# A change to a kernel

A Trainium2 kernel in Tile. Each change is traced through the code before it is run; then its result is given, and at the end why.

## The inputs

From the reference program:

~~~python
D_MODEL = 1024
BATCH = 1
SEQ = 256
DEPTH = 2
DEC_BATCH = 1
DEC_SEQ = 1024
PAST_LEN = 512
GRID_W = 64
HEAD_DIM = 64
MIX_WIDTH = D_MODEL
A_WIDTH = MIX_WIDTH // 2
A_HEADS = A_WIDTH // HEAD_DIM
B_WIDTH = MIX_WIDTH - A_WIDTH
POOL_WINDOWS = (2, 4, 8, 16)
B_GROUPS = len(POOL_WINDOWS)
B_GROUP_DIM = B_WIDTH // B_GROUPS
NA_ROWS = 8
NA_COLS = 16
NA_QCOLS = 16
NA_SPAN = NA_QCOLS + NA_COLS
C_HEADS = MIX_WIDTH // HEAD_DIM
C_KV_HEADS = 4
C_Q_WIDTH = C_HEADS * HEAD_DIM
C_KV_WIDTH = C_KV_HEADS * HEAD_DIM
C_WINDOW = 128
C_BLOCK = 128
FFN_HIDDEN = -(-8 * D_MODEL // (3 * 256)) * 256
N_AB_LAYERS = (DEPTH + 1) // 2
N_C_LAYERS = DEPTH // 2
ROPE_BASE = 10000.0
ROPE_AXIS_DIM = HEAD_DIM // 2
EPS = 1e-6
NEG_INF = -1e30
kernel_name = 'hybrid_diffusion_natten_pool_swa_step'
_drawn_inputs = setup_inputs
def setup_inputs(seed: int = 0) -> dict:
    key = jax.random.key(seed)
    ks = jax.random.split(key, 24)
    def nrm(k, shape, scale):
        return jax.random.normal(k, shape, jnp.float32) * scale
    return {
        'x_prompt': nrm(ks[0], (BATCH, SEQ, D_MODEL), 1.0),
        'x_sample': nrm(ks[1], (DEC_BATCH, DEC_SEQ, D_MODEL), 1.0),
        'cache_a_k': nrm(ks[2], (DEC_BATCH, N_AB_LAYERS, PAST_LEN, A_HEADS, HEAD_DIM), 1.0),
        'cache_a_v': nrm(ks[3], (DEC_BATCH, N_AB_LAYERS, PAST_LEN, A_HEADS, HEAD_DIM), 1.0),
        'cache_c_k': nrm(ks[4], (DEC_BATCH, N_C_LAYERS, PAST_LEN, C_KV_HEADS, HEAD_DIM), 1.0),
        'cache_c_v': nrm(ks[5], (DEC_BATCH, N_C_LAYERS, PAST_LEN, C_KV_HEADS, HEAD_DIM), 1.0),
        'c': nrm(ks[6], (DEC_BATCH, D_MODEL), 1.0),
        'c_ctx': nrm(ks[7], (D_MODEL,), 1.0),
        'w_mod': nrm(ks[8], (DEPTH, D_MODEL, 6 * D_MODEL), D_MODEL ** -0.5),
        'b_mod': nrm(ks[9], (DEPTH, 6 * D_MODEL), 0.02),
        'norm_mix': 1.0 + nrm(ks[10], (DEPTH, D_MODEL), 0.05),
        'norm_ffn': 1.0 + nrm(ks[11], (DEPTH, D_MODEL), 0.05),
        'w_in_ab': nrm(ks[12], (N_AB_LAYERS, D_MODEL, 3 * A_WIDTH + B_WIDTH), D_MODEL ** -0.5),
        'rpb_a': nrm(ks[13], (N_AB_LAYERS, A_HEADS, 2 * NA_ROWS - 1, 2 * NA_COLS - 1), 0.5),
        'w_pool': nrm(ks[14], (N_AB_LAYERS, B_GROUPS, B_GROUP_DIM, B_GROUP_DIM), B_GROUP_DIM ** -0.5),
        'pool_scale': 1.0 + nrm(ks[15], (N_AB_LAYERS, B_WIDTH), 0.05),
        'w_out_ab': nrm(ks[16], (N_AB_LAYERS, MIX_WIDTH, D_MODEL), MIX_WIDTH ** -0.5),
        'w_in_c': nrm(ks[17], (N_C_LAYERS, D_MODEL, C_Q_WIDTH + 2 * C_KV_WIDTH), D_MODEL ** -0.5),
        'sink_c': nrm(ks[18], (N_C_LAYERS, C_HEADS), 1.0),
        'w_out_c': nrm(ks[19], (N_C_LAYERS, C_Q_WIDTH, D_MODEL), C_Q_WIDTH ** -0.5),
        'w_gate_up': nrm(ks[20], (DEPTH, D_MODEL, 2 * FFN_HIDDEN), D_MODEL ** -0.5),
        'w_down': nrm(ks[21], (DEPTH, FFN_HIDDEN, D_MODEL), FFN_HIDDEN ** -0.5),
        'norm_final': 1.0 + nrm(ks[22], (D_MODEL,), 0.05),
    }
def setup_inputs(seed=0):
    import zlib
    import numpy as np
    out = dict(_drawn_inputs(seed))
    spreads = {}
    factors = {'rpb_a': 2.751, 'sink_c': 8.0}
    for name, (base, spread) in spreads.items():
        noise = np.random.default_rng([zlib.crc32(name.encode()), seed]).standard_normal(out[name].shape)
        drawn = base * np.exp(spread * noise) if base else spread * noise
        out[name] = jnp.asarray(drawn.astype(out[name].dtype))
    for name, factor in factors.items():
        out[name] = (out[name] * factor).astype(out[name].dtype)
    return out
~~~

## The kernel

This version passes the check below. Parts that the changes do not touch are left out, as marked.

~~~python
from contextlib import ExitStack
import numpy as np
import concourse.bass as bass
import concourse.tile as tile
from concourse import mybir
from concourse._compat import with_exitstack
F32 = mybir.dt.float32
F32R = mybir.dt.float32r
BF = mybir.dt.bfloat16
AF = mybir.ActivationFunctionType
OP = mybir.AluOpType
AX = mybir.AxisListType
PSUM = bass.MemoryType.PSUM
# ... lines 14 to 20 left out
HID = 2816
NHC = HID // 128
# ... lines 23 to 26 left out
SHIFT = 48
BIG = 3e38
NEG = -1e30
TB = [(0, 512), (512, 512), (1024, 256)]
# ... lines 31 to 37 left out
def mod_consts():
# ... lines 39 to 68 left out
    for g, w in enumerate(WINDOWS):
        tt = np.concatenate([np.arange(8), np.arange(PROMPT - 8, PROMPT)])
        n = np.clip(tt - w // 2 + w, 0, PROMPT) - np.clip(tt - w // 2, 0, PROMPT)
        cnt[g] = (1.0 / n).astype(np.float32).reshape(2, 8)
    return {"mask_a": mask_a.reshape(128, 6 * 384), "mask_c": mask_c, "rope": rope.reshape(128, 2 * LAT),
            "cnt": cnt.reshape(1, 64), "ident": np.eye(128, dtype=np.float32)}
def units(w):
    k, n = w.shape
    return w.reshape(k // 128, 128, n // 128, 128).transpose(2, 1, 0, 3).reshape(n // 128, 128, k)
def lay_out(x):
    f = {k: np.asarray(v) for k, v in x.items()}
    o = {}
    o["xt"] = np.concatenate([f["x_sample"][0].T, f["x_prompt"][0].T], 1).reshape(8, 128, TOK).transpose(1, 0, 2)
    o["kca"] = f["cache_a_k"][0, 0].reshape(PAST, 512).T
    o["vca"] = f["cache_a_v"][0, 0].reshape(4, 128, 512).transpose(1, 0, 2)
    o["kcc"] = f["cache_c_k"][0, 0].reshape(PAST, 256).T
    o["vcc"] = f["cache_c_v"][0, 0].reshape(4, 128, 256).transpose(1, 0, 2)
    o["cond"] = np.stack([f["c"][0], f["c_ctx"]], 0).reshape(2, 8, 128).transpose(2, 1, 0)
    o["w_mod"] = f["w_mod"].reshape(2, 8, 128, 12, 512).transpose(0, 3, 1, 2, 4)
    o["b_mod"] = f["b_mod"].reshape(2, 48, 128).transpose(2, 0, 1)
    o["norms"] = np.stack([f["norm_mix"][0], f["norm_ffn"][0], f["norm_mix"][1], f["norm_ffn"][1],
                           f["norm_final"]], 0).reshape(5, 8, 128).transpose(2, 0, 1)
    o["w_in_ab"] = units(f["w_in_ab"][0])
    o["w_out_ab"] = units(f["w_out_ab"][0])
    wc = f["w_in_c"][0]
    heads = np.array(HEADS).reshape(-1)
    o["w_in_c"] = units(np.concatenate([wc[:, :1024].reshape(D, CH, 64)[:, heads].reshape(D, 1024), wc[:, 1024:]], 1))
    o["w_out_c"] = units(f["w_out_c"][0].reshape(CH, 64, D)[heads].reshape(1024, D))
# ... lines 97 to 104 stand in the diff
    rp = np.zeros((AH, 23, 63), np.float32)
    rp[:, 4:19, 16:47] = f["rpb_a"][0]
    o["rpb"] = rp.reshape(4, 2, 23, 63).transpose(0, 2, 1, 3)
    o["sink"] = f["sink_c"][:, heads]
    o.update(mod_consts())
    return {k: np.ascontiguousarray(v) for k, v in o.items()}
@with_exitstack
def hybrid_step(ctx: ExitStack, tc: tile.TileContext, I: dict, O: list):
    nc = tc.nc
    pe, act, dve, pool, sp = nc.tensor, nc.scalar, nc.vector, nc.gpsimd, nc.sync
    ctx.enter_context(tc.manual_schedule())
    y_out, ak_out, av_out, ck_out, cv_out = O
    consts = ctx.enter_context(tc.tile_pool(name="consts", bufs=1))
    dr = ctx.enter_context(tc.tile_pool(name="dr", bufs=1, space=DRAM))
    rawp = ctx.enter_context(tc.tile_pool(name="raw", bufs=2))
    apool = ctx.enter_context(tc.tile_pool(name="apool", bufs=1))
    def open_pool(name, bufs=1, side=None, space=None):
        es = ExitStack()
        kw = dict(name=name, bufs=bufs, reuse_waits="tile")
        if side:
            kw["side"] = side
        if space is not None:
            kw["space"] = space
        p = es.enter_context(tc.tile_pool(**kw))
# ... lines 129 to 135 stand in the diff
    dve.memset(ones, 1.0)
    eps = consts.tile([128, 1], F32, name="eps")
    dve.memset(eps, EPS)
    cond_raw = consts.tile([128, 8, 2], F32, name="cond_raw")
    sp.dma_start(cond_raw, I["cond"])
# ... lines 141 to 143 left out
    act.activation(cond_raw, cond_raw, AF.Silu)
    dve.tensor_copy(cond[:, :, 0:2], cond_raw)
    bmod = consts.tile([128, 2, 48], F32, name="bmod")
    sp.dma_start(bmod, I["b_mod"])
    norms = consts.tile([128, 5, 8], F32, name="norms")
    sp.dma_start(norms, I["norms"])
    pscale = consts.tile([128, 4], F32, name="pscale")
    sinkt = consts.tile([128, CH], F32, name="sinkt")
    modv = consts.tile([128, 2, 48, 2], F32, name="modv")
    moda = consts.tile([128, 2, 2, 8, 2], F32, name="moda")
    shd = consts.tile([128, 2, 4], F32, name="shd")
    def slab(ti, j):
        p, n = apool if j == 0 or ti == 0 else bpool, TB[ti][1]
        pad = SHIFT if ti == 2 else 0
        t = p.tile([128, 8 * n + (64 if pad else 0)], F32R, name=f"A{ti}{j}")
        return t[:, pad:pad + 8 * n].rearrange("p (i c n) -> p i c n", i=2, c=4)
    class Acts:
        def __init__(self, ti):
            self.ti, self.t = ti, {}
# ... lines 163 to 168 left out
    class Background:
        def __init__(self):
            self.q = []
        def add(self, key, f, ready=0):
            self.q.append((key, ready, f))
        def space(self, key, n):
            for _ in range(n):
                self.add(key, lambda: None)
        def step(self, n=1, now=1 << 30):
            for _ in range(n):
                if not self.q or self.q[0][1] > now or self.q.pop(0)[2]():
                    return
        def need(self, key):
            while any(e[0] == key for e in self.q):
                self.q.pop(0)[2]()
        def flush(self):
            while self.q:
                self.q.pop(0)[2]()
    bg = Background()
    class Weights:
        def __init__(self, jobs, on_pool=()):
            self.on_pool, self.p, self.early, self.xraw, self.st = on_pool, None, None, None, None
            self.raws, self.units, self.hl, self.raw = [], [], {}, {}
            self.live = {"r": 0, "x": 0}
            pairs = [i for i, j in enumerate(jobs) if isinstance(j, tuple)]
            for i, j in enumerate(jobs):
                if not isinstance(j, tuple):
                    self.units.append(("u", len(self.raws)))
                    self.raws.append((j, "r"))
                elif i == pairs[0]:
                    r = []
# ... lines 200 to 206 stand in the diff
            self.load()
        def load(self):
            while self.nl < len(self.raws):
                ap, k = self.raws[self.nl]
                if self.live[k] == {"r": 2, "x": 1}[k] or (k == "x" and self.xraw is None):
                    return
                r = (rawp if k == "r" else self.xraw).tile([128, 1024], F32, name="wraw" if k == "r" else "wrawx")
                sp.dma_start(r, ap)
# ... lines 215 to 217 left out
        def free(self, r):
            self.raw.pop(r)
            self.live[self.raws[r][1]] -= 1
            self.load()
        def make(self):
# ... lines 223 to 227 left out
            if kind == "U":
                src = u
            elif kind == "A":
                src = self.st
                pool.tensor_tensor(src[:, 512:1024], u[:, 0:512], u[:, 512:1024], op=OP.add)
                pool.tensor_tensor(src[:, 0:512], g[:, 0:512], src[:, 512:1024], op=OP.subtract)
            elif kind == "B":
                pool.tensor_tensor(g[:, 0:512], g[:, 0:512], u[:, 0:512], op=OP.subtract)
                pool.tensor_tensor(g[:, 512:1024], g[:, 512:1024], self.st[:, 0:512], op=OP.add)
            if self.ns == 0 and self.early is not None:
                h = self.early.tile([128, 2, 1024], F32R, name="whl0")
            else:
                h = self.p.tile([128, 2, 1024], F32R, name="whl", bufs=4)
# ... lines 241 to 252 left out
        def take(self, n):
            i = self.pos
            self.pos += n
            self.split(i + n - 1)
            return [(j, self.hl.pop(j)) for j in range(i, i + n)]
        def done(self, i):
            self.split(i + 4)
    def dense_k(ps, w, A, ti, k):
        n = TB[ti][1]
        bg.need((ti, k))
        wh, wl = w[:, 0, 128 * k:128 * k + 128], w[:, 1, 128 * k:128 * k + 128]
        pe.matmul(ps[:, :n], wh, A[ti].part(0, k), start=(k == 0), stop=False)
        pe.matmul(ps[:, :n], wh, A[ti].part(1, k), start=False, stop=False)
        pe.matmul(ps[:, :n], wl, A[ti].part(0, k), start=False, stop=(k == 7))
    def dense(ps, w, A, ti):
        for k in range(8):
            dense_k(ps, w, A, ti, k)
    def mod_load(p, l, j, k, n, bufs):
        t = p.tile([128, n, 512], F32, name="wmod", bufs=bufs)
        sp.dma_start(t, I["w_mod"][l, j, k:k + n].rearrange("k p c -> p k c"))
        return t
    def mod_done(l, j, v):
        o = modv[:, l, 4 * j:4 * j + 4, :]
        dve.tensor_tensor(o, v, bmod[:, l, 4 * j:4 * j + 4, None].to_broadcast([128, 4, 2]), op=OP.add)
        six, half = j // 2, j % 2
        if six in (1, 4):
            k = six // 4
            g = norms[:, 2 * l + k, 4 * half:4 * half + 4, None].to_broadcast([128, 4, 2])
            dve.scalar_tensor_tensor(moda[:, l, k, 4 * half:4 * half + 4, :], o, 1.0, g, op0=OP.add, op1=OP.mult)
    def mod_now(l, j, ts):
        ps = ps_tile()
        for k in range(8):
            i = (0, 2, 1, 3)[k % 4]
            pe.matmul(ps[32 * i:32 * i + 32, :], cond[:, k, :], ts[k // 4][:, k % 4], start=(k < 4), stop=(k >= 4),
                      tile_position=(0, 32 * i))
        s = npool.tile([128, 512], F32, name="s2", bufs=3)
        act.activation(s, ps, AF.Copy)
        pt = ps_tile()
        for b in range(4):
            pe.transpose(pt[:, 128 * b:128 * b + 128], s[:, 128 * b:128 * b + 128], ident)
# ... lines 293 to 298 stand in the diff
            self.tiles = [(l, j, k) for l, j in jobs for k in range(8)]
            self.loaded, self.pos, self.nl = {}, 0, 0
            self.pending = []
            self.load(bufs)
        def load(self, upto):
# ... lines 304 to 306 left out
        def step(self):
            if self.pending:
                f = self.pending.pop(0)
                if f:
                    f()
                return True
            if self.pos >= len(self.tiles):
                return False
            l, j, k = self.tiles[self.pos]
            t = self.loaded.pop(self.pos)[:, 0]
            if k == 0:
                self.acc = [(self.sums or npool).tile([128, 512], F32, name="nacc", bufs=2) for _ in range(2)]
            for c, a in enumerate(self.acc):
                if k == 0:
                    dve.tensor_scalar(a, t, cond_raw[:, k, c:c + 1], 0.0, op0=OP.mult, op1=OP.add)
                else:
                    dve.scalar_tensor_tensor(a, t, cond_raw[:, k, c:c + 1], a, op0=OP.mult, op1=OP.add)
# ... lines 324 to 342 stand in the diff
    def mvec(l, six, k, c):
        return modv[:, l, 8 * six + k, c:c + 1]
    class Norm:
        def __init__(self, n):
            self.n = n
            self.acc = None
        def feed(self, xc, eng=pool):
            n = self.n
            if self.acc is None:
                self.acc = npool.tile([128, 512], F32, name="nacc", bufs=2)
                act.activation(self.acc[:, :n], xc, AF.Square)
            else:
                s = npool.tile([128, 512], F32, name="s2", bufs=3)
                act.activation(s[:, :n], xc, AF.Square)
                eng.tensor_tensor(self.acc[:, :n], self.acc[:, :n], s[:, :n], op=OP.add)
        def finish_a(self):
            nb = self.n // 128
            ps = ps_tile()
            for b in range(nb):
                pe.matmul(ps[:, b:b + 1], self.acc[:, 128 * b:128 * b + 128], ones[:, 0:1], start=True, stop=True)
            r = self.r = npool.tile([128, 32], F32, name="nr", bufs=2)
            act.activation(r[:, 0:nb], ps[:, 0:nb], AF.Sqrt, bias=eps, scale=1.0 / D)
            dve.reciprocal(r[:, 4:4 + nb], r[:, 0:nb])
            return True
        def finish_b(self):
            self.rstd = ps_tile()
            for b in range(self.n // 128):
                pe.transpose(self.rstd[:, 128 * b:128 * b + 128], self.r[:, 4 + b:5 + b].to_broadcast([128, 128]), ident)
    def norm_tasks(nm, x_of, l, k, ti, A, space=(0, 0)):
        n = TB[ti][1]
        c_ = COND[ti]
        t = {}
        def apply(c):
            if c < 8:
                t[c] = npool.tile([128, 512], F32, name="s2", bufs=3)
                dve.scalar_tensor_tensor(t[c][:, :n], x_of(c), moda[:, l, k, c, c_:c_ + 1], nm.rstd[:, :n],
                                         op0=OP.mult, op1=OP.mult)
                act.activation(A[ti].part(0, c), t[c][:, :n], AF.Identity, bias=mvec(l, 3 * k, c, c_))
            if c > 0:
                dve.scalar_tensor_tensor(A[ti].part(1, c - 1), t.pop(c - 1)[:, :n], mvec(l, 3 * k, c - 1, c_),
                                         A[ti].part(0, c - 1).bitcast(F32), op0=OP.add, op1=OP.subtract)
        def alloc():
            A[ti] = Acts(ti)
            return nm.finish_a()
        bg.space((ti, 0), space[0])
        bg.add((ti, 0), alloc)
        bg.space((ti, 0), space[1])
        bg.add((ti, 0), nm.finish_b)
        for c in range(9):
            bg.add((ti, max(c - 1, 0)), lambda c=c: apply(c))
    def new_x(p, ti):
        if ti < 2:
            return [p.tile([128, 512], F32, name=f"x{ti}_{c}") for c in range(8)]
        t = [p.tile([128, 4, 256], F32, name=f"x2_{i}") for i in range(2)]
        return [t[c // 4][:, c % 4, :] for c in range(8)]
    def norm_parts(nm, x, l, ti, A, g2):
        n, c_ = TB[ti][1], COND[ti]
        xc = lambda c: x[ti][c]
        def scaled(c):
            dve.scalar_tensor_tensor(xc(c), xc(c), moda[:, l, 1, c, c_:c_ + 1], nm.rstd[:, :n], op0=OP.mult, op1=OP.mult)
        def high(c):
            act.activation(A[ti].part(0, c), xc(c), AF.Identity, bias=mvec(l, 3, c, c_))
        def low(c):
            dve.scalar_tensor_tensor(A[ti].part(1, c), xc(c), mvec(l, 3, c, c_), A[ti].part(0, c).bitcast(F32),
                                     op0=OP.add, op1=OP.subtract)
        def apply(c):
            if c < 8:
                scaled(c)
                high(c)
            if c > 0:
                low(c - 1)
        def two(hi, lo, src, eng=pool):
            act.activation(hi, src, AF.Copy)
            eng.tensor_tensor(lo, src, hi.bitcast(F32), op=OP.subtract)
        def alloc():
            A[ti] = Acts(ti)
            return nm.finish_a()
        tasks = [alloc, nm.finish_b]
# ... lines 421 to 454 stand in the diff
            self.bias, self.sink = bias, sink
    class Order:
        def __init__(self, lag, **slots):
            self.lag = lag
            self.free = {k: [0] * n for k, n in slots.items()}
            self.t = {e: 0 for e in (pe, act, dve, pool)}
            self.wait, self.ready = [], []
        def add(self, prio, on, emit, after=(), take=(), give=()):
            s = {"prio": prio, "on": on, "emit": emit, "after": list(after), "take": take, "give": give, "end": None}
            self.wait.append(s)
            return s
        def run(self):
            lag = self.lag
            while self.wait or self.ready:
                for s in [s for s in self.wait if all(d["end"] is not None for d in s["after"])]:
# ... lines 470 to 472 left out
                for s in self.ready:
                    if any(len(self.free[k]) < s["take"].count(k) for k in s["take"]):
                        continue
                    own = None
                    for e, d in s["on"].items():
                        at = max([self.t[e]] + [x["end"] + (0 if e in x["on"] else lag) for x in s["after"]]
                                 + [sorted(self.free[k])[s["take"].count(k) - 1] for k in s["take"]])
                        if own is None or (at + d, at) < own[0]:
                            own = ((at + d, at), at, e, d)
                    _, at, e, d = own
                    if best is None or (at, s["prio"]) < best[0]:
                        best = ((at, s["prio"]), s, e, d)
                (at, _), s, e, d = best
# ... lines 486 to 495 left out
    def attention(p, us, NP, NT, NR, NB, lag, early, spare, bias_ns, lead):
        psS, c1 = attn_psum
        NU = len(us)
        S, P, M, T, B, PO = {}, {}, {}, {}, {}, {}
        def scores(a):
            bg.need(a)
            for u in (a, a + 1):
                S[u] = psS.tile([128, 1024], F32, name="ps_s", bufs=2)
# ... lines 504 to 545 left out
        def transposes(u, lo, hi):
            nb = us[u].nb
            if lo == 0:
                T[u] = (p.tile([128, 896], F32, name="sT", bufs=NT) if nb == 1 else
# ... lines 550 to 574 left out
        def in_turn(on, emit, after, take=(), give=()):
# ... lines 576 to 606 left out
        def combine(a):
            b, nb, nj = a + 1, us[a].nb, us[a].n // 128 // us[a].nb
            cuts = [0, 4, nj] if nj > 4 else [0, nj]
            for j0, j1 in zip(cuts, cuts[1:]):
                last = j1 == nj
# ... lines 612 to 625 left out
    def hi_lo(hi, lo, src):
        act.activation(hi, src, AF.Copy)
        dve.tensor_tensor(lo, src, hi.bitcast(F32), op=OP.subtract)
    def split_out(p, dst, src, scale=1.0):
        n = dst.shape[-1]
        t = p.tile([128, 2, 512], F32R, name="stg", bufs=4 if p is st_pool else 3)
        hi, lo = t[:, 0, 0:n], t[:, 1, 0:n]
        act.activation(hi, src, AF.Copy, scale=scale)
        if isinstance(scale, float) and scale == 1.0:
            dve.tensor_tensor(lo, src, hi.bitcast(F32), op=OP.subtract)
        else:
            dve.scalar_tensor_tensor(lo, src, scale, hi.bitcast(F32), op0=OP.mult, op1=OP.subtract)
        sp.dma_start(dst, t[:, :, 0:n].bitcast(F32))
    class Slots:
        def __init__(self, shape, names):
            self.shape, self.names, self.pools, self.i = shape, names, {}, 0
# ... lines 642 to 644 left out
        def tile(self):
            n = self.names[self.i % len(self.names)]
            self.i += 1
            return self.pools[n].tile(self.shape, F32R, name=n, bufs=1)
    def parts_in(slots, src):
        t = slots.tile()
        sp.dma_start(t.bitcast(F32), src)
# ... lines 652 to 658 stand in the diff
    def out_proj(W, x, l, A, md, xr, ready):
        nms = [Norm(n) for _, n in TB]
        A2 = [None] * 3
        dve.tensor_tensor(shd[:, l, :, None], modv[:, l, 28:32, 0:1], modv[:, l, 24:28, 0:1], op=OP.subtract)
        g2 = None
        for g in range(2):
            ws = W.take(4)
            for ti, (o, n) in enumerate(TB):
                for j, (wi, w) in enumerate(ws):
                    u = 4 * g + j
                    pt = ps_tile()
                    dense(pt, w, A, ti)
                    xc = x[ti][u]
# ... lines 672 to 685 stand in the diff
                    t = norm_parts(nms[ti], x, l, ti, A2, g2)
                    if ti < 2:
# ... lines 688 to 698 stand in the diff
        hd = [[dr.tile([128, 2, c, n], F32, name=f"hd{l}_{q}_{ti}") for ti, (_, n) in enumerate(TB)]
              for q, c in enumerate(GROUPS)]
        half = lambda t: lambda i, c: t[:, i, c]
# ... lines 702 to 711 stand in the diff
            for c in range(4):
                wh, wl = w[:, 0, off + 128 * c:off + 128 * c + 128], w[:, 1, off + 128 * c:off + 128 * c + 128]
                pe.matmul(pt, wh, t(0, c), start=(c == 0), stop=False)
# ... lines 715 to 724 stand in the diff
            sp.dma_start(t[:, :, 0:n, :].bitcast(F32), hd[q][ti])
            H[q, ti] = t
        def load_x(ti):
            x[ti] = new_x(xp, ti)
            for c in range(8):
                sp.dma_start(x[ti][c], xr[ti][:, c, :])
        def front(i, s):
            now[0] = i
            s["G"] = W.take(1)[0]
            w = s["G"][1]
            bg.need((0, 7))
# ... lines 736 to 749 stand in the diff
            dense(pg, w, A, 2)
# ... lines 751 to 764 stand in the diff
            mstep()
            m = prod(w, 512, "T1")
            z = npool.tile([128, 512], F32, name="s2", bufs=3)
# ... lines 768 to 774 stand in the diff
            pool.tensor_tensor(a, a, z, op=OP.add)
            pool.tensor_tensor(z, v, z, op=OP.add)
            mstep()
            if last:
# ... lines 779 to 822 stand in the diff
            for k in range(nk):
                wh, wl = w[:, 0, off + 128 * k:off + 128 * k + 128], w[:, 1, off + 128 * k:off + 128 * k + 128]
                pe.matmul(pt[:, :n], wh, t[:, 0, k], start=(k == 0), stop=False)
                pe.matmul(pt[:, :n], wh, t[:, 1, k], start=False, stop=False)
                pe.matmul(pt[:, :n], wl, t[:, 0, k], start=False, stop=(k == nk - 1))
            xc = x[ti][m]
            dve.scalar_tensor_tensor(xc, pt[:, :n], mvec(l, 5, m, COND[ti]), xc, op0=OP.mult, op1=OP.add)
            if nm is not None:
                nm.feed(xc)
            elif ti == 0:
# ... lines 833 to 844 stand in the diff
                load_h(0, 0)
                load_h(0, 1)
            prompt_gate(i, S[i])
            back(i, S[i])
        load_x(0)
        load_x(2)
        for ti in range(3):
            load_h(1, ti)
        for q in range(NQ):
            down(q)
            if q == NQ - 2 and md is not None:
                md.all()
            if q + 2 < NQ:
                for ti in range(3):
                    load_h(q + 2, ti)
    def psum_dense(name):
        ps, close = open_pool(name, space=PSUM)
        return lambda: ps.tile([128, 512], F32, name="psd", bufs=8), close
    ps_tile, close_ps = psum_dense("ps0")
# ... lines 864 to 867 left out
    npool, close_np = open_pool("np0")
    xin = [nx.tile([128, 8, n], F32, name=f"xin{ti}") for ti, (_, n) in enumerate(TB)]
    wp, close_wp = open_pool("w0")
    m0, close_m0 = open_pool("m0")
    for c in range(0, 8, 2):
        sp.dma_start(xin[0][:, c:c + 2, :], I["xt"][:, c:c + 2, 0:512])
    wm = {2: [mod_load(m0, 0, 2, k, 4, 4) for k in (0, 4)]}
    W = Weights([I["w_in_ab"][col[k] + i] for k, i in order0])
    W.p = wp
    wm[0] = [mod_load(m0, 0, 0, k, 4, 4) for k in (0, 4)]
    x0 = Norm(512)
# ... lines 879 to 884 left out
    A = [Acts(0), None, None]
    def apply0(c):
        t = npool.tile([128, 512], F32, name="s2", bufs=3)
# ... lines 888 to 890 left out
        dve.tensor_tensor(A[0].part(1, c), t, A[0].part(0, c).bitcast(F32), op=OP.subtract)
# ... lines 892 to 896 left out
    for ti in (1, 2):
# ... lines 898 to 903 left out
        for pt, (_, w) in zip(pts, ws0):
            dense_k(pt, w, A, 0, c)
    ws0 += W.take(2)
    for pt, (_, w) in list(zip(pts, ws0))[2:]:
# ... lines 908 to 913 left out
        for pt, (_, w) in zip(pts, ws0):
# ... lines 915 to 922 left out
    md = Mod(st_pool, [(0, j) for j in range(4, 10)], 4)
    for ti in (1, 2):
        nm = Norm(TB[ti][1])
        for c in range(8):
            bg.add((ti, 0), lambda c=c, nm=nm, ti=ti: nm.feed(xin[ti][:, c, :], dve))
        norm_tasks(nm, lambda c, ti=ti: xin[ti][:, c, :], 0, 0, ti, A)
# ... lines 929 to 955 left out
                t = npool.tile([128, 512], F32, name="s2", bufs=3)
# ... lines 957 to 971 left out
        t = npool.tile([128, PAST], F32, name="s2", bufs=3)
# ... lines 973 to 996 left out
        pt = ps_tile()
# ... lines 998 to 1003 left out
        gt = prep[hp]["G"] = (p if hp % 2 else ra).tile([128, 16, 2, 48], F32, name="G", bufs=1)
# ... lines 1005 to 1015 left out
    for gi, size in enumerate((4, 2, 2, 2, 2, 2, 2)):
        grp = order0[pos:pos + size]
        pos += size
        ws = ws0 if gi == 0 else W.take(size)
        for ti in range(3):
# ... lines 1021 to 1084 left out
    W = Weights([I["w_out_ab"][u] for u in range(8)] + ff_jobs(0) + [I["w_in_c"][col[k] + i] for k, i in order1],
                (118, 119, 120, 121))
    A = [Acts(ti) for ti in range(3)]
# ... lines 1088 to 1102 left out
        n, bufs, label = {"c": (4, 2, "Vc"), "p": (2, 2, "Vp")}.get(name, (4, 3, "V"))
# ... lines 1104 to 1124 left out
    def first_weights():
        close_ra()
        xpool, nxt["x"] = open_pool("x0", side="right")
        xt = nxt["xt"] = [new_x(xpool, ti) for ti in range(3)]
# ... lines 1129 to 1188 left out
    xt, close_x = nxt["xt"], nxt["x"]
    ps_tile, close_ps = psum_dense("ps1")
    bpool, close_b = open_pool("ab1")
    npool, close_np = open_pool("np1")
    wp, close_wp = open_pool("w1")
    W.p = wp
    mix_b(1)
    mix_b(2)
    mp, close_m = open_pool("md", side="right")
    md = Mod(mp, [(0, 10), (0, 11)], 3, mp)
    def gu_pool(W, xp, closes):
        def ready():
            for f in closes:
# ... lines 1202 to 1207 stand in the diff
        return ready
# ... lines 1209 to 1221 stand in the diff
    p, close_p = open_pool("in1")
    rope = p.tile([128, 2, LAT], F32, name="rope")
    sp.dma_start(rope, I["rope"].rearrange("p (a b) -> p a b", a=2))
    qd1 = [dr.tile([128, 2, TOK], F32, name=f"qe{i}") for i in range(8)]
    kd1 = [dr.tile([128, 2, KTOK], F32, name=f"ke{i}") for i in range(2)]
    vd1 = [dr.tile([128, 10, 128], F32, name=f"ve{i}") for i in range(2)]
    def v_out1(i, ti, t):
        o, n = TB[ti]
        m = n // 128
        pt = ps_tile()
        for j in range(m):
            pe.transpose(pt[:, 128 * j:128 * j + 128], t[:, 128 * j:128 * j + 128], ident)
        v = p.tile([128, 4, 128], F32, name="vst", bufs=1)
        act.activation(v[:, 0:m, :].rearrange("p a b -> p (a b)"), pt[:, 0:n], AF.Copy)
        sp.dma_start(vd1[i][:, o // 128:o // 128 + m, :], v[:, 0:m, :])
    def in_out1(kind, i, pt, ti):
# ... lines 1238 to 1244 left out
        act.activation(t[:, :n], pt[:, :n], AF.Copy, scale=sc)
        if ti == 2:
            sp.dma_start((ck_out if kind == "k" else cv_out)[128 * i:128 * i + 128, :], t[:, :n])
# ... lines 1248 to 1250 left out
        if ti < 2:
            r = npool.tile([128, 512], F32, name="s2", bufs=3)
# ... lines 1253 to 1270 left out
    for gi, size in enumerate((4, 2, 2, 2, 2)):
        grp = order1[pos:pos + size]
        pos += size
        ws = W.take(size)
        for ti in range(3):
# ... lines 1276 to 1305 left out
    W = Weights([I["w_out_c"][u] for u in range(8)] + ff_jobs(1))
    A = [Acts(ti) for ti in range(3)]
# ... lines 1308 to 1316 left out
    for c in range(8):
        j, key = c // 4, 18 * c
        st = prep1[j]
# ... lines 1320 to 1356 left out
    ps_tile, close_ps = psum_dense("ps2")
    npool, close_np = open_pool("np2")
    wp, close_wp = open_pool("w2")
    W.p = wp
    xpool, close_x = open_pool("x1", side="right")
    xt = [new_x(xpool, ti) for ti in range(3)]
    for k in range(8):
        for ti in range(3):
            sp.dma_start(xt[ti][k], xs[ti][:, k, :])
    xr = [dr.tile([128, 8, n], F32, name=f"xr1_{ti}") for ti, (_, n) in enumerate(TB)]
    A, g2 = out_proj(W, xt, 1, A, None, xr, gu_pool(W, xpool, []))
    def tail1(ti, nm):
        o, n = TB[ti]
        def f(c):
            x = xt[ti][c]
            dve.scalar_tensor_tensor(x, x, norms[:, 4, c:c + 1], nm.rstd[:, :n], op0=OP.mult, op1=OP.mult)
            sp.dma_start(y_out[:, c, o:o + n], x)
# ... lines 1374 to 1391 left out
def kernel(**inputs):
# ... lines 1393 to 1398 left out
    arrays, I, O = {}, {}, []
    for name, a in laid.items():
        arrays[f"in_{name}_dram"] = a
        I[name] = nc.dram_tensor(f"in_{name}_dram", a.shape, _mybir.dt.from_np(a.dtype), kind="ExternalInput").ap()
# ... lines 1403 to 1412 left out
~~~

## The check

Each version is built for the chip and then run in the instruction-level simulator with its race detector on. The run must end, and the outputs must be finite and agree with the reference within bounds. A version can fail by a data race, a semaphore race, a deadlock, NaN or inf, wrong values, a read of memory that it has not written, or a refusal by the build. The simulator fills memory that was never written with NaN and refuses most reads of bytes that still belong to an earlier tile. Tile gives a tile its slot at its first write; tiles of one tag take their slots in the order in which the code first writes them, while other ready work may be reordered; a deadlock over slots is found when the kernel is built.

## Change 1, to the kernel above

~~~diff
--- before.py
+++ after.py
@@ -97,8 +97,8 @@
     o["w_gu"] = np.stack([units(f["w_gate_up"][l]) for l in range(2)], 0)
     wd = f["w_down"].reshape(2, NHC, 128, 8, 128).transpose(0, 2, 3, 1, 4)
     o["w_down"] = np.stack([np.concatenate(
-        [wd[l, :, m:m + 2, 4 * q:4 * q + 4].reshape(128, 1024) for q in range(5) for m in range(0, 8, 2)]
-        + [wd[l, :, m:m + 4, 20:22].reshape(128, 1024) for m in (0, 4)], 0).reshape(NHC, 128, 1024)
+        [wd[l, :, m:m + 4, 0:2].reshape(128, 1024) for m in (0, 4)]
+        + [wd[l, :, m:m + 2, q:q + 4].reshape(128, 1024) for q in range(2, NHC, 4) for m in range(0, 8, 2)], 0).reshape(NHC, 128, 1024)
         for l in range(2)], 0)
     o["w_pool"] = f["w_pool"][0].transpose(1, 0, 2)
     o["pool_scale"] = f["pool_scale"][0].reshape(4, 128).T
@@ -129,7 +129,8 @@
         p_close = es.close
         return p, p_close
     padr = ctx.enter_context(tc.tile_pool(name="padr", bufs=1, side="right"))
-    padr.tile([128, 24], F32, name="pad")
+    padr.tile([128, 16], F32, name="pad")
+    consts.tile([128, 8], F32, name="padl")
     ident = consts.tile([128, 128], F32, name="ident")
     sp.dma_start(ident, I["ident"])
     ones = consts.tile([128, 64], F32, name="ones")
@@ -200,7 +201,8 @@
                     for k, ap in enumerate(a for m in pairs for a in jobs[m]):
                         r.append(len(self.raws))
                         self.raws.append((ap, "x" if k % 3 == 2 else "r"))
-                    first = [("G", 0), ("G", 1), ("A", 0), ("B", 0), ("U", 0), ("A", 1), ("B", 1), ("U", 1)]
+                    first = [(k, m) for k in ("G", "AB", "U") for m in range(2)]
+                    first = [(c, m) for k, m in first for c in k]
                     for k, m in first + [(k, m) for m in range(2, len(pairs)) for k in "GABU"]:
                         self.units.append((k, r[2 * m]))
             self.nl = self.ns = self.pos = 0
@@ -293,6 +295,12 @@
         v = npool.tile([128, 32], F32, name="mv", bufs=2)[:, 0:8].rearrange("p (b x) -> p b x", x=2)
         dve.tensor_reduce(v, pt.rearrange("p (b i x) -> p b x i", b=4, i=4)[:, :, 0:2, :], axis=AX.X, op=OP.add)
         mod_done(l, j, v)
+    class Halves:
+        def __init__(self, t):
+            self.t, self.i = t, 0
+        def tile(self, *_, **__):
+            self.i ^= 1
+            return self.t[:, 512 * self.i:512 * self.i + 512].rearrange("p (a n) -> p a n", a=1)
     class Mod:
         def __init__(self, p, jobs, bufs, sums=None):
             self.p, self.bufs, self.sums = p, bufs, sums
@@ -324,19 +332,15 @@
             self.pos += 1
             self.load(self.pos + self.bufs)
             if k == 7:
-                self.pending = [lambda: self.sum(self.acc), lambda: self.finish(l, j)]
+                acc, v = self.acc, npool.tile([128, 32], F32, name="mv", bufs=2)[:, 0:8].rearrange("p (b x) -> p b x", x=2)
+                self.pending = [None, None, lambda: self.sum(acc[0], v, 0), lambda: self.sum(acc[1], v, 1),
+                                lambda: mod_done(l, j, v)]
             return True
-        def sum(self, acc):
-            ps = ps_tile()
-            for c in range(2):
-                pe.matmul(ps[64 * c:64 * c + 64, :], ones, acc[c], start=True, stop=True, tile_position=(0, 64 * c))
-            self.s = acc[0]
-            act.activation(self.s, ps, AF.Copy)
-        def finish(self, l, j):
+        def sum(self, acc, v, c):
             pt = ps_tile()
             for b in range(4):
-                pe.transpose(pt[:, 128 * b:128 * b + 128], self.s[:, 128 * b:128 * b + 128], ident)
-            mod_done(l, j, pt.rearrange("p (b c i) -> p b c i", b=4, c=2)[:, :, :, 0])
+                pe.transpose(pt[:, 128 * b:128 * b + 128], acc[:, 128 * b:128 * b + 128], ident)
+            dve.tensor_reduce(v[:, :, c], pt.rearrange("p (b i) -> p b i", b=4), axis=AX.X, op=OP.add)
         def all(self):
             while self.step():
                 pass
@@ -421,34 +425,34 @@
         if ti != 1:
             tasks += [lambda c=c: apply(c) for c in range(9)]
             return [((ti, max(i - 3, 0)), 0, f) for i, f in enumerate(tasks)]
-        t1, (xp, ts, t3, t4) = {}, g2[1:]
+        xp, ts, t3, t4 = g2[1:]
+        def temp(in0, scalar, in1, op0, op1):
+            t = npool.tile([128, 512], F32, name="s2", bufs=3)
+            dve.scalar_tensor_tensor(t, in0, scalar, in1, op0=op0, op1=op1)
+            return t
         def instead(b, c):
             return [xp.tile([128, 512], F32R, name=f"x{b}_{k}") for k in (c, c + 4)]
+        def q22(c):
+            scaled(c + 4)
+            high(c + 4)
+            low(c + 4)
         def first(c):
+            scaled(c)
             dve.tensor_tensor(x[0][c], xc(c), x[0][c], op=OP.subtract)
             two(A[1].half(0)[:, 0, c], A[1].half(0)[:, 1, c], x[0][c])
         def second(c):
-            t = t1[c] = npool.tile([128, 512], F32, name="s2", bufs=3)
-            dve.scalar_tensor_tensor(t, x[0][c], mvec(l, 3, c + 4, 0), xc(c + 4), op0=OP.subtract, op1=OP.subtract)
-            two(ts[:, 0, c], ts[:, 1, c], t)
+            dve.scalar_tensor_tensor(x[0][c], x[0][c], mvec(l, 3, c + 4, 0), xc(c + 4), op0=OP.subtract, op1=OP.subtract)
+            two(ts[:, 0, c], ts[:, 1, c], x[0][c], pool if c % 2 else dve)
         def third(c):
-            t, u = t1.pop(c), npool.tile([128, 512], F32, name="s2", bufs=3)
-            dve.scalar_tensor_tensor(u, x[0][c + 4], mvec(l, 3, c + 4, 0), t, op0=OP.add, op1=OP.add)
+            t = temp(xc(c + 4), shd[:, l, c:c + 1], xc(c), OP.add, OP.subtract)
+            t3[c] = instead(1, c)
+            two(*t3[c], t)
+        def fourth(c):
+            t = temp(x[0][c + 4], mvec(l, 3, c + 4, 0), x[0][c], OP.add, OP.add)
             t4[c] = instead(0, c)
-            two(*t4[c], u)
-        def fourth(c):
-            high(c + 4)
-            low(c + 4)
-            u = npool.tile([128, 512], F32, name="s2", bufs=3)
-            dve.scalar_tensor_tensor(u, xc(c + 4), shd[:, l, c:c + 1], xc(c), op0=OP.add, op1=OP.subtract)
-            t3[c] = instead(1, c)
-            two(*t3[c], u)
-        def pair(c):
-            scaled(c)
-            scaled(c + 4)
-        tasks += [lambda c=c: pair(c) for c in range(4)]
-        tasks += [lambda c=c, f=f: f(c) for c in range(4) for f in (first, second, third, fourth)]
-        return [("T", 0, f) for f in tasks]
+            two(*t4[c], t, pool if c % 2 else dve)
+        return [("Q22", 0, f) for f in tasks] + [(k, 0, lambda c=c, f=f: f(c)) for k, f in (
+            ("Q22", q22), ("T1", first), ("T2", second), ("T3", third), ("T4", fourth)) for c in range(4)]
     class Unit:
         def __init__(self, n, segs, vs, out, nb=1, bias=None, sink=None):
             self.n, self.segs, self.vs, self.out, self.nb = n, segs, vs, out, nb
@@ -652,7 +656,7 @@
         return t
     def part(t, h, a, n):
         return lambda i: t[64 * h:64 * h + 64, i, a:a + n]
-    GROUPS = [4, 4, 4, 4, 4, 2]
+    GROUPS = [2, 4, 4, 4, 4, 4]
     def ff_jobs(l):
         gu = I["w_gu"][l]
         return [(gu[i], gu[NHC + i]) for i in range(NHC)] + [I["w_down"][l, i] for i in range(NHC)]
@@ -672,14 +676,14 @@
                     dve.scalar_tensor_tensor(xc, pt[:, :n], mvec(l, 2, u, COND[ti]), xc, op0=OP.mult, op1=OP.add)
                     if g == 1:
                         nms[ti].feed(x[ti][j])
-                        nms[ti].feed(xc)
+                        nms[ti].feed(xc, dve if j == 3 else pool)
                     sp.dma_start(xr[ti][:, u, :], xc)
-                    if ti == 2 and (g == 0 or j < 2):
+                    if ti == 2:
                         W.done(wi)
                     if md is not None and g == 0:
                         md.step()
                         md.step()
-                    bg.step(3)
+                    bg.step((5, 5, 4 if j else 1)[ti])
                 if g == 1:
                     if ti == 0:
                         g2 = ready()
@@ -688,11 +692,11 @@
                         bg.q += t
                     else:
                         q = bg.q
-                        bg.q = t[:1] + q[:3] + t[1:2] + q[3:5]
-                        q, t = q[5:], t[2:]
+                        bg.q = t[:1] + q[:1] + t[1:2] + q[1:2]
+                        q, t = q[2:], t[2:]
                         while q or t:
-                            bg.q += t[:1] + q[:1]
-                            q, t = q[1:], t[1:]
+                            bg.q += t[:2] + q[:1]
+                            q, t = q[1:], t[2:]
         return A2, g2
     def ffn(W, l, x, A, g2, tail, md, xr):
         gq, xp, t2, t3, t4 = g2
@@ -702,10 +706,9 @@
         quad = {"Q11": half(A[0].half(0)), "Q21": half(A[0].half(1)), "Q22": half(A[1].half(1)), "T1": half(A[1].half(0)),
                 "T2": half(t2), "T3": lambda i, c: t3[c][i], "T4": lambda i, c: t4[c][i]}
         H, now = {}, [0]
-        def mstep(n=1):
-            for _ in range(n):
-                if md is not None and now[0] > 1:
-                    md.step()
+        def mstep():
+            if md is not None and now[0] > 1:
+                md.step()
         def prod(w, off, name):
             pt = ps_tile()
             t = quad[name]
@@ -715,10 +718,12 @@
                 pe.matmul(pt, wh, t(1, c), start=False, stop=False)
                 pe.matmul(pt, wl, t(0, c), start=False, stop=(c == 3))
             return pt
+        def place(i, ti):
+            return hd[(i + 2) // 4][ti][:, :, i if i < 2 else (i + 2) % 4, :]
         def spill(i, ti, src):
             h = xp.tile([128, 2, 512], F32R, name="x2_1")
             hi_lo(h[:, 0], h[:, 1], src)
-            sp.dma_start(hd[i // 4][ti][:, :, i % 4, :], h.bitcast(F32))
+            sp.dma_start(place(i, ti), h.bitcast(F32))
         def load_h(q, ti):
             t = slab(ti, q % 2) if ti == 2 else slab(q % 2, ti)
             n = GROUPS[q]
@@ -736,14 +741,13 @@
             m = prod(w, 0, "Q11")
             a = s["a"] = gq.tile([128, 512], F32, name="ea", bufs=2)
             act.activation(a, m, AF.Copy)
-            bg.step(5)
+            bg.step(6 if i else 2)
             mstep()
             m = prod(w, 512, "Q21")
             c = s["c"] = gq.tile([128, 512], F32, name="ec", bufs=2)
             dve.tensor_tensor(c, a, m, op=OP.add)
             act.activation(c, c, AF.Silu)
-            bg.step(5)
-            mstep()
+            bg.step(6)
         def prompt_gate(i, s):
             wi, w = s["G"]
             pg = ps_tile()
@@ -751,14 +755,61 @@
             sg = s["sg"] = (npool.tile([128, 512], F32, name="nacc", bufs=2) if i < 2 else
                             npool.tile([128, 512], F32, name="s2", bufs=3))
             act.activation(sg[:, 0:256], pg[:, 0:256], AF.Silu)
-            if i == 0:
-                W.st = xp.tile([128, 1024], F32, name="x2_0")
             W.done(wi)
-            bg.step(5)
+            bg.step(2)
+        def up_prompt(i, s, w):
+            pu, sg = ps_tile(), s["sg"]
+            dense(pu, w, A, 2)
+            dve.tensor_tensor(sg[:, 0:256], sg[:, 0:256], pu[:, 0:256], op=OP.mult)
+            h = gq.tile([128, 2, 256], F32R, name="ph", bufs=1)
+            hi_lo(h[:, 0], h[:, 1], sg[:, 0:256])
+            sp.dma_start(place(i, 2), h.bitcast(F32))
+        def c21(i, s, w, v):
+            m = prod(w, 512, "T4")
+            dve.tensor_tensor(v, v, m, op=OP.add)
+            dve.tensor_tensor(s["c"], s["c"], v, op=OP.mult)
+            spill(i, 0, s["c"])
+        def c12(i, a, z):
+            act.activation(a, a, AF.Silu)
+            dve.tensor_tensor(a, a, z, op=OP.mult)
+            spill(i, 1, a)
+        def begin():
+            for i in range(2):
+                front(i, S[i])
+            for i in range(2):
+                prompt_gate(i, S[i])
+            ws = W.take(4)
+            wa, wb = ws[0::2], ws[1::2]
+            bg.need("Q22")
+            m3 = [prod(wb[i][1], 512, "Q22") for i in range(2)]
+            bg.need("T1")
+            m5 = [prod(wa[i][1], 512, "T1") for i in range(2)]
+            bg.need("T2")
+            for i in range(2):
+                m = prod(wa[i][1], 0, "T2")
+                dve.tensor_tensor(S[i]["a"], S[i]["a"], m, op=OP.add)
+                if i == 0:
+                    W.done(wa[0][0])
+            bg.need("T4")
+            for i in range(2):
+                a = S[i]["a"]
+                m = prod(wb[i][1], 0, "T3")
+                v, z = (npool.tile([128, 512], F32, name="s2", bufs=3) for _ in range(2))
+                dve.tensor_tensor(v, a, m, op=OP.add)
+                W.done(wb[i][0])
+                if i == 0:
+                    W.done(wa[1][0])
+                dve.tensor_tensor(a, a, m5[i], op=OP.add)
+                dve.tensor_tensor(z, v, m5[i], op=OP.add)
+                dve.tensor_tensor(a, a, m3[i], op=OP.add)
+                c12(i, a, z)
+                wi, w = W.take(1)[0]
+                up_prompt(i, S[i], w)
+                c21(i, S[i], w, v)
+                W.done(wi)
         def back(i, s):
             last = i == NHC - 1
-            bg.need("T")
-            a, c, sg = s["a"], s["c"], s["sg"]
+            a, c = s["a"], s["c"]
             wi, w = W.take(1)[0]
             m = prod(w, 0, "T2")
             dve.tensor_tensor(a, a, m, op=OP.add)
@@ -768,7 +819,10 @@
             act.activation(z, m, AF.Copy)
             W.done(wi)
             mstep()
-            wi, w = W.take(1)[0]
+            (wi, w), (ui, uw) = W.take(2 if last else 1) + ([] if last else [(None, None)])
+            if last:
+                up_prompt(i, s, uw)
+                load_h(0, 2)
             m = prod(w, 0, "T3")
             v = npool.tile([128, 512], F32, name="s2", bufs=3)
             dve.tensor_tensor(v, a, m, op=OP.add)
@@ -779,44 +833,34 @@
                 load_x(1)
             m = prod(w, 512, "Q22")
             dve.tensor_tensor(a, a, m, op=OP.add)
-            act.activation(a, a, AF.Silu)
-            dve.tensor_tensor(a, a, z, op=OP.mult)
-            spill(i, 1, a)
+            c12(i, a, z)
             W.done(wi)
             mstep()
-            wi, w = W.take(1)[0]
-            pu = ps_tile()
-            dense(pu, w, A, 2)
-            dve.tensor_tensor(sg[:, 0:256], sg[:, 0:256], pu[:, 0:256], op=OP.mult)
-            h = gq.tile([128, 2, 256], F32R, name="ph", bufs=1)
-            hi_lo(h[:, 0], h[:, 1], sg[:, 0:256])
-            sp.dma_start(hd[i // 4][2][:, :, i % 4, :], h.bitcast(F32))
-            if last:
-                load_h(0, 2)
-            m = prod(w, 512, "T4")
-            dve.tensor_tensor(v, v, m, op=OP.add)
-            dve.tensor_tensor(c, c, v, op=OP.mult)
-            spill(i, 0, c)
-            W.done(wi)
+            if not last:
+                ui, uw = W.take(1)[0]
+                up_prompt(i, s, uw)
+            c21(i, s, uw, v)
+            W.done(ui)
             mstep()
         def down(q):
+            n = 8 // GROUPS[q]
             if q < NQ - 1:
-                for mp in range(4):
+                for m in range(0, 8, n):
                     wi, w = W.take(1)[0]
-                    for m in (2 * mp, 2 * mp + 1):
+                    for k in range(n):
                         for ti in range(3):
-                            mix(q, m, ti, w, 512 * (m % 2), None)
+                            mix(q, m + k, ti, w, 128 * GROUPS[q] * k, None)
                     W.done(wi)
                 return
-            ws = W.take(2)
+            ws = W.take(4)
             for ti in range(3):
                 nm = Norm(TB[ti][1])
                 for m in range(8):
-                    mix(q, m, ti, ws[m // 4][1], 256 * (m % 4), nm)
-                    bg.step(1)
+                    mix(q, m, ti, ws[m // 2][1], 512 * (m % 2), nm)
+                    bg.step(2)
+                    if ti == 2 and m % 2:
+                        W.done(ws[m // 2][0])
                 tail(ti, nm)
-            for wi, _ in ws:
-                W.done(wi)
         def mix(q, m, ti, w, off, nm):
             n, t, nk = TB[ti][1], H[q, ti], GROUPS[q]
             pt = ps_tile()
@@ -833,12 +877,9 @@
                 mstep()
         NQ = len(GROUPS)
         S = [{} for _ in range(NHC)]
-        front(0, S[0])
-        front(1, S[1])
-        prompt_gate(0, S[0])
-        prompt_gate(1, S[1])
-        back(0, S[0])
-        back(1, S[1])
+        begin()
+        if md is not None:
+            md = Mod(Halves(xp.tile([128, 1024], F32, name="x2_0")), md, 2)
         for i in range(2, NHC):
             front(i, S[i])
             if i == NHC - 1:
@@ -1202,6 +1243,7 @@
                 f()
             gq, close = open_pool("gq", side="right")
             W.xraw = gq
+            W.st = wp.tile([128, 1024], F32, name="st")
             W.load()
             closers.append(close)
             return gq, xp, gq.tile([128, 2, 4, 512], F32R, name="T2"), {}, {}
@@ -1209,13 +1251,13 @@
     closers = []
     xr = [dr.tile([128, 8, n], F32, name=f"xr0_{ti}") for ti, (_, n) in enumerate(TB)]
     A, g2 = out_proj(W, xt, 0, A, md, xr, gu_pool(W, nxt["xp"], [md.all, close_m, nxt["w"]]))
-    md = Mod(wp, [(1, j) for j in range(12)], 2)
+    md = [(1, j) for j in range(12)]
     xs = [dr.tile([128, 8, n], F32, name=f"xs_{ti}") for ti, (_, n) in enumerate(TB)]
     A1 = [None] * 3
     def tail0(ti, nm):
         for c in range(8):
             sp.dma_start(xs[ti][:, c, :], xt[ti][c])
-        norm_tasks(nm, lambda c: xt[ti][c], 1, 0, ti, A1, ((8, 1), (6, 1), (0, 1))[ti])
+        norm_tasks(nm, lambda c: xt[ti][c], 1, 0, ti, A1, (1, 1))
     ffn(W, 0, xt, A, g2, tail0, md, xr)
     closers.pop()()
     A = A1
~~~

### Trace

**Step 1. Hunks in order.**
- `o["w_down"]`: the two-block group moves first.
- pad tiles: 24 becomes 16 on the right plus 8 in `consts`.
- `first`: unit order becomes G0 G1 A0 B0 A1 B1 U0 U1.
- `Halves`: hands out alternating 512-column halves of one tile.
- `Mod`: the column sum uses PE transposes and a DVE reduce; the pending list has five entries.
- `norm_parts`: tasks carry keys Q22, T1 to T4; `second` works in `x[0][c]`.
- `GROUPS` is [2,4,4,4,4,4].
- `out_proj`: `W.done` at every ti == 2, with new step counts and queue interleave.
- `mstep` loses its count; `place` is new; `front` loses one `mstep`.
- `begin`, `up_prompt`, `c21`, `c12` are new; `back` takes two units at the last i.
- `down` follows the new groups.
- `md` becomes `Mod(Halves(xp.tile([128, 1024], F32, name="x2_0")), md, 2)`.
- `W.st` moves to `wp`; `md` outside becomes a list; `tail0` spacing becomes (1, 1).

**Step 2. Down weights.** Do layout and use agree? Group 0 gives `wd[l, :, m:m + 4, 0:2]`, flat offset 256·m + 128·k. `down(0)` has n = 4, two units, offset `128 * GROUPS[q] * k` = 256k. For q = 1 to 4, n = 2 with offset 512k, four units each. The last takes 4 units at `512 * (m % 2)`. The total is 2 + 16 + 4 = 22 = NHC. `place`: i = 1 gives hd[0] index 1, i = 2 gives hd[1] index 0, i = 21 gives hd[5] index 3. These agree.

**Step 3. Unit order.** Units 8 to 15 are G0, G1, A0, B0, A1, B1, U0, U1. `front` takes 8 and 9, `W.take(4)` takes 10 to 13, and `ws[0::2]` is A0, A1. B0 reads `st` before A1 rewrites it. `W.done(7)` reaches unit 11, and `W.st` exists since `ready()` at ti == 0 of g = 1. The freeing of raw tiles stands in lines left out.

**Step 4. `whl` slots in `begin`.** At i = 0, done(10), done(11) and done(12) split up to 16. Then U0 (14) is done, which splits up to 18 while B1 (13) is still unread in T3. Live are 13, 15, 16, 17, so one new tile waits for B1. Can that close a cycle? The read of B1 is the PE matmul of T3 at i = 1. Its predecessors on PE, and the PSUM readers they need, come earlier in code than the split. It is a stall only.

**Step 5. PSUM in `begin`.** `m3` and `m5` hold four banks, T2 uses two that DVE reads at once, then T3, pu and T4 follow. At i = 1 only m3[1] and m5[1] are still held. With slots taken from the free ones, eight suffice.

**Step 6. Norm tasks.** `first` scales `x1_c` before reading it; q22 has already scaled `x1_{c+4}`. `third` reads both into `t` before `instead(1, c)` replaces those tags, and nothing reads x[1][c] afterwards. `fourth` reads `x[0][c + 4]` and the updated `x[0][c]` before replacing them. The values match the old formulas. `bg.need("T4")` empties T3 as well, since T3 stands earlier in the queue.

**Step 7. Mod sums.** `v` is filled in column c by two reduces over 128 entries of transposed data, partition sums as before. `acc` is a local, so the next job's `self.acc` does not disturb it. `cond_raw` is the fp32 scalar operand. The values hold.

**Step 8. Lifetime of the Halves tile.** Every weight tile of `md` now lies in one tile with the tag `x2_0`. The tag is not private: `new_x(p, 2)` does `p.tile([128, 4, 256], F32, name=f"x2_{i}")`, and `load_x(2)` calls it on `xp`. Pools made by `open_pool` have bufs = 1 by default. Is `md` finished when `load_x(2)` is emitted?

Steps needed: each of the 12 jobs takes 8 tile steps and 5 pending steps, as `if self.pending` pops one entry a call, `None` included. That is 13 · 12 = 156.

Steps given in the loop i = 2 to 21: `front` has one `mstep()` after Q11. `back` has one before T1, one after T1's `W.done`, one after the two pool adds, one after Q22's `W.done` and one at the end. That is 6 · 20 = 120.

Before the change there were 7 · 20 = 140 calls against 12 · (8 + 2) = 120 needed, and the tiles lay in `wp`.

**Step 9. State at `load_x(2)`.** After 120 steps nine jobs (117 steps) are over and the tenth has done k = 0, 1, 2. So `pos` is 75 of 96. With bufs 2 about 77 tiles are loaded, and some 19 loads remain. The code goes on with `load_x(0)`, `load_x(2)`, three `load_h(1, ti)`, then `down(q)`. There `mix` calls `mstep()` for ti == 0, and `md.all()` comes at q == NQ − 2. Those steps issue `sp.dma_start(t, I["w_mod"]...)` into the Halves tile and read it on DVE.

**Step 10. Following the wait.** The new `x2_0` tile is first written by `sp.dma_start(x[2][0], ...)`. It needs the only slot, held by the Halves tile until its last accessor. Those accessors include DMAs issued later on the same SP queue, behind the stalled one. SP therefore waits for work that SP itself has yet to issue.

Would issuing those loads early break the cycle? DVE has the same order: `mix(0, 0, 2)` updates `x[2][0]` before later accumulations of `md`, which must finish to release the old tile. PE and PSUM then back up. Under `manual_schedule`, with code order kept on an engine, this cycle closes on every schedule. Layer 0 meets it; layer 1 has `md` None.

**Step 11. Remaining places.** `load_h(0, 0)` and `load_h(0, 1)` reuse A00 and A01 after the last Q11 and Q21 reads. `load_h(0, 2)` follows the last prompt dense. `W.st` takes 4 KiB in `wp`, what the two old `wmod` buffers took. The pads keep 24 columns in sum.

**Step 12. Weighing.** The certain fault is the single `x2_0` slot claimed by `load_x(2)` while 36 `md` steps still use the older tile. The forecast is a slot deadlock found at the build. A smaller chance is that freer reordering lets the `md` work pass ahead of the stalled load.

Verdict before the run: it deadlocks (chance of passing: 7 in 100).

### Result

The version deadlocked.

~~~text
DeadlockException: Deadlock detected!
Tile whl_11033 (needed by I-11034, InstActivation from kernel.py::243) is waiting for a slot of tag 'whl' (without tag= or offset=, a tile's tag is its name) of pool 'w1' (bufs=4); all of that tag's slots are held by whl_10721, whl_10761, whl_10858, whl_10885.
Tile x2_0_10909 (needed by I-10911, InstDMACopy from kernel.py::735) is waiting for a slot of tag 'x2_0' (without tag= or offset=, a tile's tag is its name) of pool 'x0' (bufs=1); all of that tag's slots are held by x2_0_6636.
Tile psd_11017 (needed by I-11018, InstMatmult from kernel.py::869) is waiting for a slot of tag 'psd' (without tag= or offset=, a tile's tag is its name) of pool 'ps1' (bufs=8); all of that tag's slots are held by psd_10944, psd_10952, psd_10963, psd_10971, psd_10979, psd_10990, psd_10998, psd_11006.
If the tiles on a line above must be live at the same time, raise bufs= for their tag or give some of them another tag.
  line 1447, in kernel: with _tile.TileContext(nc) as tc:
~~~

## Trying a fix

Steps 8 to 10 found it: `x2_0_6636` is the `Halves` tile, and `x2_0_10909` is the tile that I-10911 of `load_x(2)` writes. The `whl_11033` and `psd_11017` lines are `down` work behind it. The 36 missing `md` steps must precede that load.

~~~diff
--- before.py
+++ after.py
@@ -889,4 +889,6 @@
             back(i, S[i])
         load_x(0)
+        if md is not None:
+            md.all()
         load_x(2)
         for ti in range(3):
~~~

`md.all()` now emits the 36 remaining steps before `load_x(2)`, so every accessor of the `Halves` tile precedes its replacement, and the later `mstep` and `md.all()` calls find nothing. The drained sums take banks and `nacc` slots whose earlier users are already emitted. What remains is a fault the build never reached: the final `W.take(4)` with four `whl` slots. It looks sound from the printed lines, so passing is likelier. Chance of passing: 77 in 100.

The patched version passed the check.

The run confirms that finishing `md` before `load_x(2)` cures the slot deadlock; the patched version was not run on a chip. It gives up the planned overlap of the last 36 steps with `down`: the layer-0 `mstep()` in `mix` and the later `md.all()` then find nothing. That every load is issued by then rests on `Mod.load`, partly left out. Two steps per `mstep()`, 240 in the loop for the 156 needed, would also emit all of them before `load_x(2)`; that was not run.

## Why change 1 failed

The rule comes from the code and the message: `x2_0` of pool `x0` has one slot, and a later tile gets it only after the earlier tile's last access. So work on the earlier tile that is left after that claim must be able to finish without the new tile; placing all of it before the claim, as the patch does, is the plain way to make sure.

On a chip. The build stops while the instructions are being ordered, so no program exists and nothing reaches a chip.

The trace in hindsight. Steps 8 to 10 decided it and hold: 156 steps needed, 120 given, 36 left, and the one `x2_0` slot claimed in between. The message confirms the waiting `x2_0` tile and, as step 10 said, full PSUM behind it. Step 9's 77 loaded tiles rest on the partly left-out body of `load`, and step 10's claim for every schedule rests on a reading of `manual_schedule` that no printed line proves; the result fits both. The stall on `whl` in step 4 is not settled by the failure alone, but the patched version keeps the same order in `begin` and passes.

To carry over. When background work moves into a tile whose tag is claimed again later, count the steps the work needs against those the loops give before that claim. Recount when the same change lengthens each job and removes a step call.
